# A change to a kernel

A Trainium2 kernel in raw Bass for eight cores. Each change is traced through the code before it is run; then its result is given, and at the end why.

## The inputs

From the reference program:

~~~python
D_MODEL = 2048
BATCH = 4
SEQ = 2048
DEPTH = 1
GRID_W = 64
CTX_LEN = 256
HEAD_DIM = 128
N_Q_HEADS = 12
N_KV_HEADS = 4
Q_PER_KV = N_Q_HEADS // N_KV_HEADS
N_FOURIER_GROUPS = 4
FOURIER_GROUP_DIM = 128
ATTN_WIDTH = N_Q_HEADS * HEAD_DIM
KV_WIDTH = N_KV_HEADS * HEAD_DIM
FOURIER_WIDTH = N_FOURIER_GROUPS * FOURIER_GROUP_DIM
IN_WIDTH = ATTN_WIDTH + 2 * KV_WIDTH + FOURIER_WIDTH
MIX_WIDTH = ATTN_WIDTH + FOURIER_WIDTH
D_FF = 4 * D_MODEL
Q_BLOCK = 128
ROPE_THETA = 10000.0
ROPE_AXIS_DIM = HEAD_DIM // 2
N_MOD = 6
EPS = 1e-6
kernel_name = "hybrid_gqa_fourier_dit_prefix_layer"
def setup_inputs(seed: int = 0) -> dict:
    key = jax.random.key(seed)
    ks = jax.random.split(key, 16)
    f32 = jnp.float32
    n = lambda k, shape, s: jax.random.normal(k, shape, f32) * s
    return {
        "x": n(ks[0], (BATCH, SEQ, D_MODEL), 1.0),
        "c": n(ks[1], (BATCH, D_MODEL), 1.0),
        "ctx": n(ks[2], (BATCH, CTX_LEN, D_MODEL), 1.0),
        "c_ctx": n(ks[3], (D_MODEL,), 1.0),
        "w_ada": n(ks[4], (DEPTH, D_MODEL, N_MOD * D_MODEL), D_MODEL ** -0.5),
        "b_ada": n(ks[5], (DEPTH, N_MOD * D_MODEL), 0.02),
        "norm1_g": 1.0 + n(ks[6], (DEPTH, D_MODEL), 0.02),
        "w_in": n(ks[7], (DEPTH, D_MODEL, IN_WIDTH), D_MODEL ** -0.5),
        "q_norm_g": 1.0 + n(ks[8], (DEPTH, HEAD_DIM), 0.02),
        "k_norm_g": 1.0 + n(ks[9], (DEPTH, HEAD_DIM), 0.02),
        "w_fourier": n(ks[10], (DEPTH, N_FOURIER_GROUPS, FOURIER_GROUP_DIM, FOURIER_GROUP_DIM), FOURIER_GROUP_DIM ** -0.5),
        "w_out": n(ks[11], (DEPTH, MIX_WIDTH, D_MODEL), MIX_WIDTH ** -0.5),
        "norm2_g": 1.0 + n(ks[12], (DEPTH, D_MODEL), 0.02),
        "w_mlp1": n(ks[13], (DEPTH, D_MODEL, D_FF), D_MODEL ** -0.5),
        "w_mlp2": n(ks[14], (DEPTH, D_FF, D_MODEL), D_FF ** -0.5),
        "final_norm_g": 1.0 + n(ks[15], (D_MODEL,), 0.02),
    }
~~~

## The kernel

This version passes the check below. Parts that the changes do not touch are left out, as marked.

~~~python
import heapq
from itertools import chain
import numpy as np
from contextlib import ExitStack
import concourse.bass as bass
import concourse.mybir as mybir
from concourse.bass_utils import run_bass_kernel_spmd
F32 = mybir.dt.float32
BF16 = mybir.dt.bfloat16
ALU = mybir.AluOpType
AF = mybir.ActivationFunctionType
AX = mybir.AxisListType
D = 2048
SEQ = 2048
BATCH = 4
NOWN = 1024
NQH = 12
NKV = 4
EPS = 1e-6
KB = 1024
ENGS = ('pe', 'act', 'dve', 'pool', 'sp')
LAT = {'pe': 0.16, 'act': 0.1, 'dve': 0.108, 'pool': 0.15, 'sp': 0.075}
TAIL = {'pe': 0.164, 'act': 0.12, 'dve': 0.09, 'pool': 0.15, 'sp': 0.0}
DMA_START = 4.5
DMA_RATE = 340e3
DMA_LAT = 2.0
PASSES = 8
class Rec:
    def __init__(self, nc):
        self.nc = nc
        self.ops = []
        self.base = {}
        self.dma_cnt = {}
        self.level = 0.0
        self.lag = 0
    def buf(self, name, off, shape, dt=F32):
        n = int(np.prod(shape))
        t = self.nc.alloc_sbuf_tensor_at(name, [128, n], dt, offset=self.sb0 + off)
        a = t[:, :]
        self.base[a.tensor.name] = ('S', off)
        if len(shape) == 2:
            a = a.rearrange("p (a b) -> p a b", a=shape[0])
        elif len(shape) == 3:
            a = a.rearrange("p (a b c) -> p a b c", a=shape[0], b=shape[1])
        return a
    def spans(self, ap):
# ... lines 47 to 65 left out
        return out
    def add(self, eng, fn, reads=(), writes=(), dur=0.1, dma=None, nbytes=0, level=None, after=(), far=((), ())):
        r = [x for a in reads for x in self.spans(a)] + [('D', i, i + 1) for i in far[0]]
        w = [x for a in writes for x in self.spans(a)] + [('D', i, i + 1) for i in far[1]]
        i = len(self.ops)
        if dma is not None:
            self.dma_cnt[dma] = self.dma_cnt.get(dma, 0) + 16
            ev = ('d', dma, self.dma_cnt[dma])
        else:
            ev = ('c', eng, i)
        self.ops.append(dict(i=i, eng=eng, fn=fn, r=r, w=w, dur=dur, dma=dma, nbytes=nbytes, ev=ev, after=after,
                             prio=(self.level if level is None else level, i + self.lag)))
        return i
    @staticmethod
    def fs(ap):
        n = 1
        for s in ap.shape[1:]:
            n *= s
        return n
    def mms(self, items, level=None, more=False):
        dur = 0.0
        for o, l, r, a, b in items:
# ... lines 88 to 96 left out
        def fn(e):
            for o, l, r, a, b in items:
                ins = e.matmul(o, lhsT=l, rhs=r, start=a, stop=b, skip_group_check=more)
            return ins
        self.add('pe', fn, [x for it in items for x in (it[1], it[2])], [it[0] for it in items], dur, level=level)
    def acc(self, out, pairs, step=4, level=None):
        n = len(pairs)
        for k in range(0, n, step):
            self.mms([(out, l, r, q == 0, q == n - 1) for q, (l, r) in list(enumerate(pairs))[k:k + step]], level)
    def trs(self, items, ident, level=None):
        def fn(e):
            for o, i_ in items:
                ins = e.transpose(out=o, in_=i_, identity=ident)
            return ins
        self.add('pe', fn, [it[1] for it in items] + [ident], [it[0] for it in items], 0.055 * len(items), level=level)
# ... lines 112 to 127 left out
    def tt(self, out, a, b, op, eng='dve', level=None):
        n = self.fs(out)
        if eng == 'dve':
            half = not self.inps(a, b) and all(x.dtype == BF16 for x in (out, a, b))
            dur = (n / (2 if half else 1) + 80 + 58 * self.inps(a, b)) / 960.
        else:
            dur = 0.25 + n * 1.85e-3
        self.add(eng, lambda e: e.tensor_tensor(out=out, in0=a, in1=b, op=op), [a, b], [out], dur, level=level)
    def stt(self, out, a, s, b, op0, op1, level=None):
        self.add('dve', lambda e: e.scalar_tensor_tensor(out=out, in0=a, scalar=s, in1=b, op0=op0, op1=op1),
                 [a, b] + ([] if isinstance(s, float) else [s]), [out], (self.fs(out) + 64 + 58 * self.inps(a, b)) / 960., level=level)
    def ts(self, out, a, s1, s2, op0, op1=None, level=None):
        kw = {} if op1 is None else dict(op1=op1)
        self.add('dve', lambda e: e.tensor_scalar(out=out, in0=a, scalar1=s1, scalar2=s2, op0=op0, **kw),
                 [a] + [s for s in (s1, s2) if s is not None and not isinstance(s, float)], [out],
                 (self.fs(out) / (1 if self.inps(a) else 2) + 64) / 960., level=level)
    def copy(self, out, in_, eng='dve', level=None):
        if eng == 'act':
            self.add('act', lambda e: e.copy(out=out, in_=in_), [in_], [out], 0.051 + self.fs(in_) / 1.2e3, level=level)
        else:
            self.add('dve', lambda e: e.tensor_copy(out=out, in_=in_), [in_], [out], (self.fs(out) + 50) / 960., level=level)
    def inps(self, *aps):
        return any(self.base[a.tensor.name][0] == 'P' for a in aps)
    def memset(self, out, v, eng='dve', level=None):
        self.add(eng, lambda e: e.memset(out, v), [], [out], 0.1, level=level)
    def dma(self, q, out, in_, key, load=True, level=None, after=(), far=((), ())):
        nb = 4 * 128 * (self.fs(out) if load else self.fs(in_))
        return self.add(q, lambda e: e.dma_start(out=out, in_=in_), [] if load else [in_], [out] if load else [],
                        0.55 if q == 'pool' else 0.45, dma=key, nbytes=nb, level=level, after=after, far=far)
# ... lines 157 to 162 left out
        index = {s: {c: k for k, c in enumerate(sorted(cuts[s]))} for s in cuts}
# ... lines 164 to 230 left out
    def list_schedule(self, took):
# ... lines 232 to 251 left out
        while len(order) < len(ops):
            best = None
            for e in ENGS:
# ... lines 255 to 258 left out
                else:
                    continue
                if best is None or t < best[0]:
                    best = (t, e)
            t, e = best
            while pend[e] and pend[e][0][0] <= t:
                _, p, i = heapq.heappop(pend[e])
                heapq.heappush(avail[e], (p, i))
# ... lines 267 to 270 left out
            done = free[e] + TAIL[e]
            if op['dma'] is not None:
                issued[e].append((free[e], i))
                done = free[e] + took[i]
            op['t1'] = done
            order.append(op)
            for q in succ[i]:
                if i not in ops[q]['pre']:
                    est[q] = max(est[q], free[e])
                else:
                    same = ops[q]['eng'] == e and op['dma'] is None
                    to = ops[q]['eng']
                    est[q] = max(est[q], free[e] if same and e == 'pe' else done + (0.1 if same else LAT[to]))
                npred[q] -= 1
                if npred[q] == 0:
                    heapq.heappush(pend[ops[q]['eng']], (est[q], ops[q]['prio'], q))
        return order, issued
    def plan(self):
# ... lines 289 to 296 left out
        for op in self.order:
# ... lines 298 to 301 left out
            for q, hard in op['pre'].items():
                o = self.ops[q]
                if o['dma'] is not None:
                    evs.append((0, o['ev'][1], o['ev'][2], q))
                elif o['eng'] == eng == 'pe':
                    continue
                else:
                    evs.append((1, o['eng'], pos[q], q))
            for kind, a, b, q in sorted(evs, key=lambda x: (x[0], x[1], -x[2])):
                k = ('d', a) if kind == 0 else ('c', a)
                if kn.get(k, -1) >= b:
                    continue
                waits.append((kind, a, b, q))
                kn[k] = b
                if kind == 1:
                    signal.add(q)
                for k2, v in snap[q].items():
                    if kn.get(k2, -1) < v:
                        kn[k2] = v
            op['waits'] = waits
# ... lines 322 to 328 left out
    def emit(self, stack):
# ... lines 330 to 333 left out
        esem = {e: stack.enter_context(nc.semaphore('s_' + e)) for e in ENGS}
        dsem = {k: stack.enter_context(nc.semaphore('d_' + str(k))) for k in self.dma_cnt}
        per = {e: [o for o in self.order if o['eng'] == e] for e in ENGS}
        def run(name, eng):
            for op in per[name]:
# ... lines 339 to 343 left out
                ins = op['fn'](eng)
                if op['dma'] is not None:
                    ins.then_inc(dsem[op['dma']], 16)
                elif op['i'] in self.sig:
                    ins.then_inc(esem[name], 1)
            if name == 'sp':
                for k, v in self.dma_cnt.items():
                    if k.startswith('out'):
                        eng.wait_ge(dsem[k], v)
        with nc.Block() as block:
            @block.tensor
            def _(e):
                run('pe', e)
            @block.scalar
            def _(e):
                run('act', e)
            @block.vector
            def _(e):
                run('dve', e)
            @block.gpsimd
            def _(e):
                run('pool', e)
            @block.sync
            def _(e):
                run('sp', e)
ORDER = [8, 14, 10, 12, 9, 15, 11, 13, 0, 6, 2, 4, 1, 7, 3, 5, 16, 17]
KSEQ = [4, 5, 8, 7, 9, 6, 10, 0, 11, 1, 12, 2, 13, 3, 14, 15, 16, 17]
KORDER = [ORDER[n] for n in KSEQ if n < 16]
NPAIR = 32
GROUPS = [10, 9, 9, 4]
KH = max(GROUPS)
QUADS = (3, 0, 1, 2)
DORDER = [(0, 1, 2, 3, 4, 5, 6, 7), (7, 6, 1, 0, 3, 2, 5, 4), (0, 1, 2, 3, 4, 5, 6, 7)]
STAY = (6, 7)
BETWEEN = {(0, 0): 0, (1, 0): 1, (1, 4): 2, (2, 0): 3}
PARTS = [(0, 0, 512), (1, 0, 256), (1, 256, 384), (1, 384, 512)]
LAST = [[(12, 4, 'pool', 1), (0, 4, 'dve', 2), (4, 4, 'dve', 2), (8, 4, 'dve', 2)],
        [(12, 4, 'pool', 1), (0, 4, 'dve', 2), (4, 4, 'dve', 2), (8, 4, 'dve', 2)],
        [(12, 4, 'pool', 2), (0, 4, 'dve', 4), (4, 4, 'dve', 4), (8, 4, 'dve', 4)],
        [(12, 4, 'pool', 2), (0, 4, 'dve', 4), (4, 4, 'dve', 4), (8, 4, 'dve', 4)]]
CB = {}
CF = {}
def _slots():
    o = 0
    for n, w in (('ident', 128), ('ones', 128), ('selb', 384), ('dft2', 16), ('rr2', 8)):
        CB[n] = (o, w)
        o += w
    CB['_'] = (o, 0)
    o = 0
    for n, w in (('g1', 16), ('g2', 16), ('fg', 16), ('bada', 96), ('c', 32), ('qg', 256), ('kg', 256), ('dmask', 1), ('sgn', 1)):
        CF[n] = (o, w)
        o += w
    CF['_'] = (o, 0)
_slots()
def build_program():
    nc = bass.Bass("TRN2", target_bir_lowering=False)
    R = Rec(nc)
    def din(name, shape, dt=F32):
        return nc.dram_tensor(name, list(shape), dt, kind="ExternalInput").ap()
# ... lines 403 to 409 left out
    w1_d = din("w1", [NPAIR * 128, 4 * 1024])
    w2_d = din("w2", [(len(GROUPS) - 1) * 8 * 128, 4 * KH * 128])
    w2l_d = din("w2l", [128, 16 * 1024])
    wf_d = din("w_f", [128, 512])
# ... lines 414 to 422 left out
    mid_d = nc.dram_tensor("mid", [32 * 128, 512], F32, kind="Internal").ap()
    out_d = nc.dram_tensor("out", [2 * 16 * 128, 512], F32, kind="ExternalOutput").ap()
    with ExitStack() as st:
        slab_bytes = 207 * KB + 768
        st.enter_context(nc.sbuf_tensor("slab", [128, slab_bytes // 4], F32))
        R.sb0 = nc.sbuf_base - slab_bytes
        psum = [st.enter_context(nc.psum_tensor("ps_%d" % b, [128, 512], F32)) for b in range(8)]
        PS = [p[:, :] for p in psum]
        for b in range(8):
            R.base[PS[b].tensor.name] = ('P', b * 2048)
        PSB = [p[:, :].bitcast(BF16) for p in psum]
        o = [0]
        def small(name, shape, dt=F32):
            n = int(np.prod(shape)) * (2 if dt == BF16 else 4)
            b = R.buf(name, o[0], shape, dt)
            o[0] += -(-n // 32) * 32
            return b
# ... lines 440 to 449 left out
        BV = small('bv', [512])
# ... lines 451 to 453 left out
        IDF, RHO = [R.buf(n_, o[0] + 512 * i, [128]) for i, n_ in enumerate(('identf', 'rho'))]
        SQA = small('sqa', [512])
        o_sqa = o[0] - 2 * KB
        assert o[0] <= 11.5 * KB, o[0]
        def cbv(n):
            return cb[:, CB[n][0]:CB[n][0] + CB[n][1]]
        def cfv(n):
            return cf[:, CF[n][0]:CF[n][0] + CF[n][1]]
# ... lines 462 to 465 left out
        qg2, kg2 = cfv('qg'), cfv('kg')
        def at(name, kb, shape, dt=F32):
            return R.buf(name, int((kb - 0.5 if kb < 144 else kb) * KB), shape, dt)
        H = [at('h_%d' % i, 12 + 4 * i, [16, 128], BF16) for i in range(8)]
        WU = at('wu', 60, [16, 512], BF16)
        WV = at('wv', 76, [16, 512], BF16)
        WK = at('wk', 92, [16, 512], BF16)
        WQ = [at('wq_0', 60, [16, 512], BF16), at('wq_1', 44, [16, 512], BF16)]
        Ue = at('ue', 44, [4, 512], BF16)
        Uo = at('uo', 48, [4, 512], BF16)
        HF = [at('hf_%d' % i, 52 + 4 * i, [16, 128], BF16) for i in range(2)]
        qT = [at('qT_%d' % i, kb, [4, 1024], BF16) for i, kb in enumerate((76, 92, 100))]
        mixF = at('mixF', 84, [4, 1024], BF16)
        kT = at('kT', 108, [4, 2304], BF16)
        V = at('v', 126, [18, 4, 130], BF16)
        AD0 = [at('wada_%d' % i, 108 + 8 * i, [16, 256], BF16) for i in range(4)]
        ADM = [at('wadm', 160, [16, 256], BF16)]
        AD1 = [at('wadb_%d' % i, 144 + 8 * i, [16, 256], BF16) for i in range(3)]
        XS = [at('xs_%d' % i, kb, [16, 128]) for i, kb in enumerate((144, 152, 160, 192, 176, 184))]
        XI = [4, 1, 5, 2, 0, 3, 0, 1, 2, 3, 0, 1, 2, 3, 0, 1, 1, 0]
        SQ = [at('sqx_%d' % i, kb, [16, 128], BF16) for i, kb in enumerate((168, 200))]
        Y = [at('y_%d' % i, 176 + 2 * i, [512]) for i in range(4)]
        YL = Y + [at('yl_%d' % i, kb, [512]) for i, kb in enumerate((186, 190, 172, 174))]
        YK = [at('yk_%d' % i, kb, [512]) for i, kb in enumerate((168, 170, 174))]
        T1 = [at('t1_%d' % i, 184 + 2 * i, [512]) for i in range(2)]
        T2 = [at('t2_%d' % i, 188 + 2 * i, [512]) for i in range(2)]
        XB = [at('xb_%d' % i, 192 + i, [512], BF16) for i in range(2)]
        BR = [at('br_%d' % i, 192 + i, [512], BF16) for i in range(2)]
        BRQ = [at('brq_%d' % i, 84 + i, [512], BF16) for i in range(2)]
        BK, BKC, BVD = [at(n, 194 + 2 * i, [512]) for i, n in enumerate(('bk', 'bkc', 'bvd'))]
        BQ = [R.buf('bq_0', o_sqa, [512]), at('bq_1', 196, [512])]
        ROP = [at('rope_%d' % i, 200 + i, [2, 128]) for i in range(2)]
        RQ = [at('ropeq_%d' % i, 198 + 6 * i, [4, 128]) for i in range(2)]
        ROG = [at('ropeg_%d' % i, 202 + i, [256]) for i in range(2)]
        UA = at('ua', 204, [512])
        CT = at('dftc', 144, [4, 512], BF16)
        ST = at('dfts', 148, [4, 512], BF16)
        AB = [at('ab_%d' % i, 156 + i, [512], BF16) for i in range(4)]
        WCS = at('wcs', 204, [3, 4, 128], BF16)
        RR = at('rr', 152, [4, 512], BF16)
        WFT = at('wft', 156, [512])
        CCS = at('ccs', 158, [256])
        PT = [at('pt_%d' % i, (168, 169, 170, 171, 172, 173, 206)[i], [512], BF16) for i in range(7)]
        OT = [at('ot_%d' % i, 174 + i, [4, 128], BF16) for i in range(2)]
        WO = [at('wo_%d' % i, 12 + 16 * i, [16, 512], BF16) for i in range(4)]
        A0 = [at('acc_0', 144, [8, 512]), at('acc_1', 176, [8, 512])]
        A1 = at('acc_2', 108, [16, 512])
        H20 = at('h2_0', 160, [16, 512], BF16)
        H21 = [at('h2_1', 140, [4, 512], BF16), at('h2_2', 192, [12, 512], BF16)]
        SQN = [at('sqn_%d' % i, 204 + i, [512], BF16) for i in range(2)]
        SQB = at('sqb', 206, [512], BF16)
        TMP = [BV, cf[:, CF['qg'][0]:CF['qg'][0] + 512]]
        HSA = at('hs_a', 144, [8, 512], BF16)
        HS1 = at('hs_1', 152, [8, 512], BF16)
        HS2 = at('hs_2', 176, [8, 512], BF16)
        WC = [at('wc_%d' % i, 60 + 8 * i, [4, 8, 128], BF16) for i in range(2)]
        WRAW = [at('wr_%d' % i, 12 + 5 * i, [2, KH, 128], BF16) for i in range(4)]
        WSUM = [at('ws_%d' % i, 32 + 2.5 * i, [KH, 128], BF16) for i in range(4)]
        A2 = [at('a2_%d' % i, kb, [KH, 512], BF16) for i, kb in enumerate((76, 86, 96, 42, 108, 118, 128))]
        AL = at('al', 52, [8, 512], BF16)
        PL = [A2[c][:, KH - 1, :] for c in range(7)] + [AL[:, i, :] for i in range(8)] + [at('al_1', 188, [512], BF16)]
        PLS = [PL[7:11], PL[11:15], PL[0:4], PL[4:7] + PL[15:16]]
        TT = ([at('tt_%d' % i, kb, [512]) for i, kb in enumerate((106, 184, 186, 204))] + TMP + [SQA])
        W2L = [at('wl_%d' % i, kb, [n, 8, 128], BF16) for i, (kb, n) in enumerate(((140, 2), (200, 2), (138, 1), (190, 1), (76, 4), (86, 4), (108, 2)))]
        AR = [at('ar_%d' % i, 60 + 2 * i, [512]) for i in range(8)]
        AF_ = {k: at('accf_%d' % i, kb, [4, 512]) for i, (k, kb) in enumerate((((0, 0), 60), ((1, 0), 68), ((0, 2), 144), ((1, 2), 152),
                                                                            ((0, 1), 160), ((0, 3), 168), ((1, 1), 176), ((1, 3), 192)))}
        TN = [at('tn_%d' % i, 96 + 2 * i, [512]) for i in range(2)]
        def ACCF(tg, d):
            return AF_[tg, d // 4][:, d % 4, :]
        def ACC(tg, d):
            return A1[:, d, :] if tg else A0[d // 8][:, d % 8, :]
        def H2(tg, k):
            if tg == 0:
                return H20[:, k, :]
            return H21[0][:, k, :] if k < 4 else H21[1][:, k - 4, :]
        def rows(t, i, n=128):
            return t[i * n:(i + 1) * n, :]
        cnt = {}
        def rot(name, n):
            cnt[name] = cnt.get(name, -1) + 1
            return cnt[name] % n
        R.level = 0
        R.dma('sp', cf, cf_d[:, :], 'cf')
        R.dma('sp', IDF, idf_d[:, :], 'idf')
        R.dma('pool', cb, cb_d[:, :], 'cb')
        R.memset(shp, 0.0)
# ... lines 553 to 555 left out
        def ada(i, slots, key, dlevel, level, banks, after=(), parts=1):
            m, sub = i // 8, i % 8
            s = rot(key, len(slots))
            w = slots[s]
            kk = 16 // parts
            for q in range(parts):
                d = R.dma('pool', w[:, kk * q:kk * q + kk, :].rearrange("p k n -> p (k n)"), rows(wada_d, i)[:, 256 * kk * q:256 * kk * (q + 1)],
                          '%s%d_%d' % (key, s, q), level=dlevel, after=after)
                after = [d]
            R.level = level
            b = banks[rot('adab', len(banks))]
            R.mms([(PS[b][:, 2 * j:2 * j + 2], w[:, k, 128 * j:128 * (j + 1)], st_[:, k, :], k == 0, k == 15)
                   for j in range(2) for k in range(16)])
# ... lines 569 to 579 left out
        def bias_rows(w, bank, level, br=BR):
            R.level = level
            R.mms([(PS[bank][32 * j:32 * j + 32, :], shp[:, q + j, :], w[:, q + j, :], q == 0, q == 12)
                   for q in range(0, 16, 4) for j in range(4)])
            R.copy(br[0], PS[bank])
            R.tt(br[1], PS[bank], br[0], ALU.subtract)
        def bias_bc(sel, bank, dst, br=BR):
            R.mms([(PS[bank], sel, br[0], True, False), (PS[bank], sel, br[1], False, True)])
            R.copy(dst, PS[bank])
        def bias_col(w, bank, dst, scale):
            R.mms([(PS[bank][:, q:q + 1], w[:, k, q * 128:(q + 1) * 128], shp[:, k, 0:1], k == 0, k == 15)
                   for q in range(4) for k in range(16)])
            R.ts(dst, PS[bank][:, 0:4], scale, None, ALU.mult)
        def load_win(cbk, dst, key, level, after=()):
            for q in range(2):
                after = [R.dma('pool', dst[:, 8 * q:8 * q + 8, :].rearrange("p k n -> p (k n)"),
                               rows(win_d, cbk)[:, 4096 * q:4096 * (q + 1)], '%s_%d' % (key, q), level=level, after=after)]
            return after
        def load_quarter(w, w_d, q, key, level, after):
            return [R.dma('pool', w[:, 4 * q:4 * q + 4, :].rearrange("p k n -> p (k n)"), w_d[:, 2048 * q:2048 * (q + 1)],
                          '%s_%d' % (key, q), level=level, after=after)]
# ... lines 601 to 605 left out
        def evac(out, in_, which, n=2):
            R.copy(out, in_, 'act' if rot(which, n) == 0 else 'dve')
        def head_norm(y, slot, on_act=False):
            t2 = T2[slot]
            c = qst[:, rot('qst', 16), :]
            if on_act:
# ... lines 612 to 620 left out
        def h3(a):
            return a.rearrange("p (h d) -> p h d", h=4)
        def qk(bank, y, rstd, bias, rope, g2, dst, late=False, slot=None, on_act=False):
            if late:
                R.tt(y, y, bias, ALU.add)
            else:
                R.stt(y, PS[bank], rstd, bias, ALU.mult, ALU.add)
            s = rot('t12', 2) if slot is None else slot
            t1, t2, xb = T1[s], T2[s], XB[s]
            rh = head_norm(y, s, on_act)
            if rope is None:
                R.tt(h3(t1), h3(y), g2[:, 0:128].unsqueeze(1).to_broadcast([128, 4, 128]), ALU.mult)
            else:
# ... lines 634 to 648 left out
        def qk_out(xb, dst, tbank):
            R.trs([(PSB[tbank][:, h * 128:(h + 1) * 128], xb[:, h * 128:(h + 1) * 128]) for h in range(4)], ident)
            evac(dst, PSB[tbank][:, 0:512].rearrange("p (h n) -> p h n", h=4), 'evk')
        NF = 6
# ... lines 653 to 679 left out
        NLATE = 8
        def vu(n):
# ... lines 682 to 706 left out
            def proj(w, b, step=4):
                R.acc(PS[b], [(h[:, k, :], w[:, k, :]) for k in range(16)], step)
                return b
# ... lines 710 to 715 left out
            def keys():
# ... lines 717 to 719 left out
                if n < NLATE:
                    R.act(y, PS[b], AF.Copy, scale=rstd)
                def link(slot=None):
                    R.level = 1
                    rope = None
                    if r == 0:
                        c = rot('ropek', 16)
                        assert ORDER[n] == KORDER[c]
                        rope = ROP[c // 2 % 2]
                        if c % 2 == 0:
                            R.dma('sp', rope.rearrange("p k n -> p (k n)"), rows(ropek_d, c // 2), 'rope%d' % (c // 2 % 2))
                        rope = rope[:, c % 2, :]
                    qk(b, y, rstd, BKC if r else BK, rope, kg2, kT[:, :, t * 128:(t + 1) * 128], n < NLATE, slot, True)(7 - rot('tb', 2))
# ... lines 733 to 758 left out
        def load_wq(cbk, level):
            load_win(cbk, WQ[cbk % 2], 'wq%d' % (cbk % 2), level)
# ... lines 761 to 763 left out
        R.level = 1.6
# ... lines 765 to 769 left out
        def mb():
            return 4 + rot('misc', 2)
# ... lines 772 to 817 left out
        def q_block(cbk, pbanks, tbanks, tiles=range(8)):
            w = WQ[cbk % 2]
            bq = BQ[cbk % 2]
            if cbk:
                bias_rows(w, tbanks[rot('tq', len(tbanks))], R.level)
                bias_bc(selb[0], tbanks[rot('tq', len(tbanks))], bq)
            for t in tiles:
                h, rstd = hslot[t]
                b = pbanks[rot('pq', len(pbanks))]
                R.acc(PS[b], [(h[:, k, :], w[:, k, :]) for k in range(16)])
                yield qk(b, Y[rot('yd', 4)], rstd, bq, RQ[t // 4][:, t % 4, :], qg2, qT[cbk][:, :, t * 128:(t + 1) * 128])
        def load_rq(i):
            R.dma('sp', RQ[i].rearrange("p k n -> p (k n)"), ropeq_d[:, 512 * i:512 * (i + 1)], 'ropeq%d' % i)
        load_rq(0)
        load_rq(1)
        R.level = 1.8
# ... lines 834 to 864 left out
        R.level = 2
        SC = float(128) ** -0.5
        late = []
        sides = side()
        AHEAD = 60
# ... lines 870 to 895 left out
            def out(ot=ot, q=q):
                b = 6 + rot('tq', 2)
                R.trs([(PSB[b][:, i * 128:(i + 1) * 128], ot[:, i, :]) for i in range(4)], ident)
                R.copy(q, PSB[b][:, 0:512])
            late.append(out)
        late.pop(0)()
        R.level = 3
# ... lines 903 to 906 left out
        def square_sum(a, i, ps):
            if i == 0:
                R.act(SQA, a, AF.Square)
                return
            sq = SQN[rot('sqn', 2)]
            R.act(sq, a, AF.Square)
            if i < 14:
                R.tt(SQB if i == 13 else SQA, SQA, sq, ALU.add, eng='pool')
            if i == 13:
                R.mms([(ps, ones, SQB, True, False)])
            if i > 13:
                R.mms([(ps, ones, sq, False, i == 15)])
        def rstd_row(ps):
            R.act(ps, ps, AF.Ln, scale=1.0 / D, bias=EPS)
            R.act(ps, ps, AF.Exp, scale=-0.5)
        def mix(k, tg):
            return (qT + [mixF])[k // 4][:, k % 4, tg * 512:(tg + 1) * 512]
        def norm2(tg):
            rstd_row(PS[6 + tg])
            for d in range(16):
                s = rot('tmp', 2)
                tm = TMP[s]
                R.tt(tm, ACC(tg, d), PS[6 + tg], ALU.mult)
                R.act(H2(tg, d), tm, AF.Identity, scale=gs2[:, d:d + 1], bias=modcol[:, 3, d, 0:1])
# ... lines 931 to 939 left out
        R.level = 3
        for tg in range(2):
            for d in (8, 12, 0, 4):
                src = A1[:, d:d + 4, :] if tg else A0[d // 8][:, d % 8:d % 8 + 4, :]
                R.dma('sp', mid_d[(tg * 16 + d) * 128:(tg * 16 + d + 4) * 128, :].rearrange("(g p) n -> p g n", p=128),
                      src, 'ms%d_%d' % (tg, d), load=False, far=((), range(tg * 16 + d, tg * 16 + d + 4)))
        h0, h21 = H20, H21[1]
        B11, B21, B12, B22 = [h0[:, 0:4, :], h0[:, 4:8, :]], [h0[:, 8:12, :], h0[:, 12:16, :]], [H21[0], h21[:, 0:4, :]], [h21[:, 4:8, :], h21[:, 8:12, :]]
        def two(buf):
            return [buf[:, 0:4, :], buf[:, 4:8, :]]
        def combine(dst, a, b, op):
            for d_, a_, b_ in zip(dst, a, b):
                R.tt(d_, a_, b_, op)
        R.ts(ng, modcol[:, 5, :, 0], -1.0, None, ALU.mult)
        R.level = 4
        gcol, ncol = (lambda d: modcol[:, 5, d, 0:1]), (lambda d: ng[:, d:d + 1])
        flat = lambda a: a.rearrange("p k n -> p (k n)")
        def temp():
            return TT[rot('tt', len(TT))]
        def squared(dst, src, tmp):
            R.act(tmp, src, AF.Relu)
            R.act(dst, tmp, AF.Square)
        def slots(j):
            return [A2[c][:, j, :] for c in range(7)]
        def a2_sums(of):
            b11, b22, b12, b21, s1, s2, s3 = of
            R.tt(s2, b11, b12, ALU.add)
            R.tt(s3, b21, b22, ALU.add)
            R.tt(b21, b11, b21, ALU.subtract)
            R.tt(s1, b11, b22, ALU.add)
            R.tt(b12, b22, b12, ALU.subtract)
        for p in range(2):
            R.dma('pool', WC[p].rearrange("p q k n -> p (q k n)"), rows(w1_d, p), 'wc%d' % p)
        combine(two(HSA), B11, B21, ALU.subtract)
        for tg in range(2):
            for p in range(2):
                for f in range(2):
                    b = rot('ab', 6)
                    qd = [QUADS.index(2 * f), QUADS.index(2 * f + 1)]
                    R.acc(PS[b], [(WC[p][:, qd[k // 8], k % 8, :], H2(tg, k)) for k in range(16)])
                    squared(A2[((0, 3), (2, 1))[tg][f]][:, p, :], PS[b], TT[rot('tc', 3)])
# ... lines 981 to 986 left out
        class Unit:
            def __init__(self, n, src, kh, b11, b22, b3, b4, b1, b6, b7):
                self.n, self.src, self.kh = n, src, kh
                self.P, self.Q, self.R = [PS[3 * (n % 2) + i] for i in range(3)]
                self.rhs = dict(m5=b22, m2=b11, m3=b3, m4=b4, m1=b1, m6=b6, m7=b7)
                wa, wb = WRAW[2 * (n % 2)], WRAW[2 * (n % 2) + 1]
                half = lambda w, i: w.rearrange("p a k n -> p (a k n)")[:, i * kh * 128:(i + 1) * kh * 128]
                self.a22, self.a11, self.a12, self.a21 = half(wa, 0), half(wa, 1), half(wb, 0), half(wb, 1)
                self.w = wa, wb
            def load(self, i):
                n = 2 * self.kh * 128
                return R.dma('pool', self.w[i].rearrange("p a k n -> p (a k n)")[:, 0:n], self.src[:, n * i:n * i + n], 'wr%d' % (2 * (self.n % 2) + i))
            def sums(self):
                n = self.kh * 128
                self.s1, self.s5, self.s2 = [flat(WSUM[rot('ws', 4)])[:, 0:n] for _ in range(3)]
                R.tt(self.s1, self.a11, self.a22, ALU.add)
                R.tt(self.s5, self.a11, self.a12, ALU.add)
                R.tt(self.s2, self.a21, self.a22, ALU.add)
                R.tt(self.a12, self.a22, self.a12, ALU.subtract)
                R.tt(self.a21, self.a11, self.a21, ALU.subtract)
            def product(self, bank, w, m, start, stop):
                r = self.rhs[m]
                for k in range(0, self.kh, 4):
                    R.mms([(bank, w[:, i * 128:(i + 1) * 128], r[i], start and i == 0, stop and i == self.kh - 1)
                           for i in range(k, min(k + 4, self.kh))], more=not start)
            def first(self):
                self.s, self.r = temp(), temp()
                self.product(self.P, self.a22, 'm4', True, True)
                R.copy(self.s, self.P, 'act')
            def second(self):
                self.product(self.Q, self.a11, 'm3', True, True)
                R.tt(self.s, self.s, self.Q, ALU.add)
            def mid(self):
                self.product(self.R, self.s1, 'm1', True, True)
                self.take_r()
                self.product(self.P, self.s5, 'm5', False, True)
                self.take_12()
                self.product(self.Q, self.s2, 'm2', False, True)
                self.take_21()
            def last(self):
                self.product(self.P, self.a12, 'm7', False, True)
                self.take_11()
                self.product(self.Q, self.a21, 'm6', False, True)
                self.take_22()
        class Up(Unit):
            def __init__(self, n, pair, dst):
                pick = lambda *parts: [t[:, i, :] for t in parts for i in range(4)]
                self.dst = dst
                super().__init__(n, rows(w1_d, pair), 8, pick(*B11), pick(*B22), pick(*B12), pick(*two(HSA)), pick(*two(HS1)), pick(*two(HS2)), pick(*B21))
            def take_r(self):
                R.copy(self.r, self.R, 'act')
            def take_12(self):
                t = temp()
                R.tt(t, self.P, self.s, ALU.subtract)
                squared(self.dst[2], t, t)
            def take_21(self):
                R.tt(self.s, self.Q, self.s, ALU.subtract)
                squared(self.dst[3], self.s, self.s)
            def take_11(self):
                t = temp()
                R.tt(t, self.r, self.P, ALU.subtract)
                squared(self.dst[0], t, t)
            def take_22(self):
                R.tt(self.r, self.r, self.Q, ALU.subtract)
                squared(self.dst[1], self.r, self.r)
                if len(self.dst) == 7:
                    a2_sums(self.dst)
        class Down(Unit):
            def __init__(self, n, g, d, kh):
                self.d, self.g = d, g
                pick = lambda c: [A2[c][:, i, :] for i in range(kh)]
                super().__init__(n, rows(w2_d, 8 * g + d), kh, *[pick(c) for c in (0, 1, 2, 3, 4, 5, 6)])
                self.spots = [(0, d), (1, d), (0, d + 8), (1, d + 8)]
                self.end = g == len(GROUPS) - 2
                self.at = [ACCF(*k) if self.end else AR[d % 2 * 4 + i] for i, k in enumerate(self.spots)]
                self.col = [f(d + 8 * i) for f in (gcol, ncol) for i in range(2)]
            def fetch(self):
                if self.g == 1 and self.d in STAY:
                    return
                for i, (tg, d) in enumerate(self.spots):
                    t = tg * 16 + d
                    R.dma('sp', self.at[i], rows(mid_d, t), 'al%d' % t if self.end else 'ar%d' % (self.d % 2 * 4 + i), far=((t,), ()))
            def keep(self, i):
                if not self.end and not (self.g == 0 and self.d in STAY):
                    tg, d = self.spots[i]
                    t = tg * 16 + d
                    R.dma('sp', rows(mid_d, t), self.at[i], 'as%d' % (self.d % 2 * 4 + i), load=False, far=((), (t,)))
            def take(self, i, c, src):
                R.stt(self.at[i], src, self.col[c], self.at[i], ALU.mult, ALU.add)
            def take_r(self):
                self.take(0, 0, self.R)
                self.take(3, 1, self.R)
                self.take(1, 2, self.s)
                self.take(2, 3, self.s)
            def take_12(self):
                self.take(1, 0, self.P)
                self.keep(1)
            def take_21(self):
                self.take(2, 1, self.Q)
                self.keep(2)
            def take_11(self):
                self.take(0, 2, self.P)
                self.keep(0)
            def take_22(self):
                self.take(3, 3, self.Q)
                self.keep(3)
        units = []
        base = 0
        plain = NPAIR - GROUPS[-1]
        for g, size in enumerate(GROUPS[:-1]):
            units += [(Up, base + j, slots(j)) for j in range(size) if base + j > 1]
            base += size
            for i, d in enumerate(DORDER[g]):
                if (g, i) in BETWEEN:
                    j = BETWEEN[g, i]
                    units.append((Up, plain + j, PLS[j]))
                units.append((Down, g, d, size))
        made = {}
        def load(i, half):
            if i < len(units):
                if half == 0:
                    made[i] = units[i][0](i, *units[i][1:])
                return made[i].load(half)
        def load_late(k, after=()):
            lo = sum(w.shape[1] for w in W2L[:k])
            n = W2L[k].shape[1]
            R.dma('pool', W2L[k].rearrange("p d j n -> p (d j n)"), w2l_d[:, 1024 * lo:1024 * (lo + n)], 'wl%d' % k, after=after)
        fetched = []
        for i in range(2):
            load(i, 0)
            load(i, 1)
        made[0].sums()
        for i, spec in enumerate(units):
            u = made[i]
            u.first()
            if i:
                made[i - 1].last()
                sent = load(i + 1, 1)
            u.second()
            if i >= len(units) - 5 and i < len(units) - 1:
                load_late(i - len(units) + 5, [sent])
            u.mid()
            if i + 1 < len(units):
                made[i + 1].sums()
            load(i + 2, 0)
            ahead = [j for j in range(i + 1, min(i + 3, len(units))) if units[j][0] is Down][:1]
            if ahead and (spec[0] is Down or ahead[0] == i + 1) and ahead[0] not in fetched:
                fetched.append(ahead[0])
                made[ahead[0]].fetch()
        for k in (4, 5, 6):
            load_late(k)
        made[len(units) - 1].last()
        W2LF = [w[:, i, :, :].rearrange("p j n -> p (j n)") for w in W2L for i in range(w.shape[1])]
        LASTB = [[PLS[i][c] for c in cc for i in range(4)] for cc in ((0, 3), (2, 1))]
        def stage_b(d, tg, lo=0, hi=512):
            bank = 4 + rot('bb', 4)
            R.acc(PS[bank][:, lo:hi], [(W2LF[d][:, j * 128:(j + 1) * 128], LASTB[tg][j][:, lo:hi]) for j in range(8)])
            a = ACCF(tg, d)[:, lo:hi]
            R.stt(a, PS[bank][:, lo:hi], modcol[:, 5, d, 0:1], a, ALU.mult, ALU.add)
        for n, (tg, lo, hi) in enumerate(PARTS):
            w = hi - lo
            for d in range(16):
                R.level = 4
                stage_b(d, tg, lo, hi)
                a = ACCF(tg, d)[:, lo:hi]
                if n == 0:
                    square_sum(a, d, PS[n])
                else:
                    sq = SQN[rot('sqn', 2)][:, lo:hi]
                    R.act(sq, a, AF.Square)
                    R.mms([(PS[n][:, lo:hi], ones, sq, d == 0, d == 15)])
# ... lines 1158 to 1164 left out
            for d0, g, eng, step in LAST[n]:
                grp = lambda d, m: AF_[tg, d // 4][:, d % 4:d % 4 + m, lo:hi]
                for d in range(d0, d0 + g, step):
                    a = grp(d, step)
                    R.tt(a, a, (rp if eng == 'dve' else rb).unsqueeze(1).to_broadcast([128, step, w]), ALU.mult, eng=eng)
                R.dma('sp', out_d[(tg * 16 + d0) * 128:(tg * 16 + d0 + g) * 128, lo:hi].rearrange("(g p) n -> p g n", p=128), grp(d0, g),
                      'out%d' % rot('out', 4), load=False)
        R.emit(st)
    build_program.rec = R
    return nc
def _order(h):
    out = []
    for p in (h, 1 - h):
        k = 2 * np.arange(256) + p
        four = [k, 1024 - k, SEQ - k, 1024 + k]
        if p == 0:
            for a, v in zip(four, (0, 512, 1536, 1024)):
                a[0] = v
        out += four
    return np.concatenate(out)
_CONST_CACHE = {}
def _consts():
# ... lines 1187 to 1190 left out
    inv = 10000.0 ** (-np.arange(0, 64, 2, dtype=np.float64) / 64.0)
    ar = (t // 64)[:, None] * inv[None, :]
    ac = (t % 64)[:, None] * inv[None, :]
    cos = np.concatenate([np.cos(ar), np.cos(ac)] * 2, axis=1)
    sin = np.concatenate([np.sin(ar), np.sin(ac)], axis=1)
    rope = np.concatenate([cos[:, 0:64], sin], axis=1)
    c = np.arange(128)
# ... lines 1198 to 1200 left out
    for h in range(2):
# ... lines 1202 to 1208 left out
        C, S = np.cos(ang), np.sin(ang)
# ... lines 1210 to 1228 left out
        cb[0, o:o + 8] = rr[:, 512:514].reshape(8)
        half.append(dict(dft_c=tab(C), dft_s=tab(S), dft_r=np.ascontiguousarray(rr[:, 0:512].reshape(1, 2048).astype(f)), cb=cb,
                         rope_k=np.ascontiguousarray(rope[order].astype(f).reshape(16, 128, 128)[KORDER].reshape(8, 2, 128, 128).transpose(0, 2, 1, 3).reshape(1024, 256)),
                         rope_q=np.ascontiguousarray(rope[order[0:1024]].astype(f).reshape(8, 128, 128).transpose(1, 0, 2).reshape(128, 1024))))
    _CONST_CACHE.update(half=half, ch=np.ascontiguousarray(ch.astype(f)))
    return _CONST_CACHE
def _in_maps(x, c, ctx, c_ctx, w_ada, b_ada, norm1_g, w_in, q_norm_g, k_norm_g, w_fourier,
             w_out, norm2_g, w_mlp1, w_mlp2, final_norm_g):
    K = _consts()
    f = np.float32
    A = lambda a: np.ascontiguousarray(np.asarray(a, dtype=f))
# ... lines 1240 to 1242 left out
    def cols(w, n):
        w = np.asarray(w, dtype=f)
        return A(w.reshape(16, 128, -1, n).transpose(2, 1, 0, 3)).reshape(-1, 16 * n)
# ... lines 1246 to 1251 left out
    t2 = np.asarray(w_mlp2[0], dtype=f).reshape(NPAIR, 2, 128, 2, 8, 128)
    w2 = np.zeros((len(GROUPS) - 1, 8, 128, 4 * KH * 128), f)
    at = 0
    for g, size in enumerate(GROUPS[:-1]):
        q = t2[at:at + size].transpose(4, 2, 3, 1, 0, 5).reshape(8, 128, 4, size * 128)[:, :, list(QUADS)]
        w2[g, :, :, 0:4 * size * 128] = q.reshape(8, 128, -1)
# ... lines 1258 to 1289 left out
def unpack(results):
    out = np.zeros((BATCH, SEQ, D), np.float32)
    for core in range(8):
        b, h = core // 2, core % 2
        o = np.asarray(results[core]["out"]).reshape(2, 16, 128, 512).transpose(0, 3, 1, 2).reshape(NOWN, D)
        out[b, _order(h)[0:NOWN]] = o
    return out
_PROG = {}
def kernel(**inputs):
    if 'nc' not in _PROG:
        _PROG['nc'] = build_program()
    res = run_bass_kernel_spmd(_PROG['nc'], _in_maps(**inputs), core_ids=list(range(8)))
    return unpack(res.results)
~~~

## The check

Each version is built for the chip and then run in the instruction-level simulator with its race detector on. The run must end, and the outputs must be finite and agree with the reference within bounds. A version can fail by a data race, a semaphore race, a deadlock, NaN or inf, wrong values, a read of memory that it has not written, or a refusal by the build. The simulator fills memory that was never written with NaN and refuses most reads of bytes that still belong to an earlier tile.

## Change 1, to the kernel above

~~~diff
--- before.py
+++ after.py
@@ -375,7 +375,8 @@
 QUADS = (3, 0, 1, 2)
 DORDER = [(0, 1, 2, 3, 4, 5, 6, 7), (7, 6, 1, 0, 3, 2, 5, 4), (0, 1, 2, 3, 4, 5, 6, 7)]
 STAY = (6, 7)
-BETWEEN = {(0, 0): 0, (1, 0): 1, (1, 4): 2, (2, 0): 3}
+PLACE = [(0, 1, 2, 0, 1, 2, 0, 1), (1, 0, 2, 1, 0, 2, 1, 0)]
+BETWEEN = {(1, 0): (2,), (2, 0): (0, 1, 3)}
 PARTS = [(0, 0, 512), (1, 0, 256), (1, 256, 384), (1, 384, 512)]
 LAST = [[(12, 4, 'pool', 1), (0, 4, 'dve', 2), (4, 4, 'dve', 2), (8, 4, 'dve', 2)],
         [(12, 4, 'pool', 1), (0, 4, 'dve', 2), (4, 4, 'dve', 2), (8, 4, 'dve', 2)],
@@ -526,8 +527,8 @@
         PL = [A2[c][:, KH - 1, :] for c in range(7)] + [AL[:, i, :] for i in range(8)] + [at('al_1', 188, [512], BF16)]
         PLS = [PL[7:11], PL[11:15], PL[0:4], PL[4:7] + PL[15:16]]
         TT = ([at('tt_%d' % i, kb, [512]) for i, kb in enumerate((106, 184, 186, 204))] + TMP + [SQA])
-        W2L = [at('wl_%d' % i, kb, [n, 8, 128], BF16) for i, (kb, n) in enumerate(((140, 2), (200, 2), (138, 1), (190, 1), (76, 4), (86, 4), (108, 2)))]
-        AR = [at('ar_%d' % i, 60 + 2 * i, [512]) for i in range(8)]
+        W2L = [at('wl_%d' % i, kb, [n, 8, 128], BF16) for i, (kb, n) in enumerate(((140, 2), (200, 2), (138, 1), (12, 5), (108, 2), (76, 4)))]
+        AR = [at('ar_%d' % i, (60 + 2 * i) if i < 8 else (36 + 2 * i), [512]) for i in range(12)]
         AF_ = {k: at('accf_%d' % i, kb, [4, 512]) for i, (k, kb) in enumerate((((0, 0), 60), ((1, 0), 68), ((0, 2), 144), ((1, 2), 152),
                                                                             ((0, 1), 160), ((0, 3), 168), ((1, 1), 176), ((1, 3), 192)))}
         TN = [at('tn_%d' % i, 96 + 2 * i, [512]) for i in range(2)]
@@ -1058,19 +1059,20 @@
                 super().__init__(n, rows(w2_d, 8 * g + d), kh, *[pick(c) for c in (0, 1, 2, 3, 4, 5, 6)])
                 self.spots = [(0, d), (1, d), (0, d + 8), (1, d + 8)]
                 self.end = g == len(GROUPS) - 2
-                self.at = [ACCF(*k) if self.end else AR[d % 2 * 4 + i] for i, k in enumerate(self.spots)]
+                self.slot = 0 if self.end else 4 * PLACE[g][DORDER[g].index(d)]
+                self.at = [ACCF(*k) if self.end else AR[self.slot + i] for i, k in enumerate(self.spots)]
                 self.col = [f(d + 8 * i) for f in (gcol, ncol) for i in range(2)]
             def fetch(self):
                 if self.g == 1 and self.d in STAY:
                     return
                 for i, (tg, d) in enumerate(self.spots):
                     t = tg * 16 + d
-                    R.dma('sp', self.at[i], rows(mid_d, t), 'al%d' % t if self.end else 'ar%d' % (self.d % 2 * 4 + i), far=((t,), ()))
+                    R.dma('sp', self.at[i], rows(mid_d, t), 'al%d' % t if self.end else 'ar%d' % (self.slot + i), far=((t,), ()))
             def keep(self, i):
                 if not self.end and not (self.g == 0 and self.d in STAY):
                     tg, d = self.spots[i]
                     t = tg * 16 + d
-                    R.dma('sp', rows(mid_d, t), self.at[i], 'as%d' % (self.d % 2 * 4 + i), load=False, far=((), (t,)))
+                    R.dma('sp', rows(mid_d, t), self.at[i], 'as%d' % (self.slot + i), load=False, far=((), (t,)))
             def take(self, i, c, src):
                 R.stt(self.at[i], src, self.col[c], self.at[i], ALU.mult, ALU.add)
             def take_r(self):
@@ -1097,9 +1099,7 @@
             units += [(Up, base + j, slots(j)) for j in range(size) if base + j > 1]
             base += size
             for i, d in enumerate(DORDER[g]):
-                if (g, i) in BETWEEN:
-                    j = BETWEEN[g, i]
-                    units.append((Up, plain + j, PLS[j]))
+                units += [(Up, plain + j, PLS[j]) for j in BETWEEN.get((g, i), ())]
                 units.append((Down, g, d, size))
         made = {}
         def load(i, half):
@@ -1118,22 +1118,26 @@
         made[0].sums()
         for i, spec in enumerate(units):
             u = made[i]
-            u.first()
+            turn = i and spec[0] is Down and units[i - 1][0] is Up and len(units[i - 1][2]) == 7
+            if not turn:
+                u.first()
             if i:
                 made[i - 1].last()
                 sent = load(i + 1, 1)
+            if turn:
+                u.first()
             u.second()
-            if i >= len(units) - 5 and i < len(units) - 1:
-                load_late(i - len(units) + 5, [sent])
+            if i >= len(units) - 4:
+                load_late(i - len(units) + 4, [x for x in (sent,) if x is not None])
             u.mid()
             if i + 1 < len(units):
                 made[i + 1].sums()
             load(i + 2, 0)
-            ahead = [j for j in range(i + 1, min(i + 3, len(units))) if units[j][0] is Down][:1]
-            if ahead and (spec[0] is Down or ahead[0] == i + 1) and ahead[0] not in fetched:
-                fetched.append(ahead[0])
-                made[ahead[0]].fetch()
-        for k in (4, 5, 6):
+            for j in (i + 1, i + 2):
+                if j < len(units) and units[j][0] is Down and j not in fetched:
+                    fetched.append(j)
+                    made[j].fetch()
+        for k in (4, 5):
             load_late(k)
         made[len(units) - 1].last()
         W2LF = [w[:, i, :, :].rearrange("p j n -> p (j n)") for w in W2L for i in range(w.shape[1])]
~~~

### Trace

1. The hunks in order.
 - `PLACE` is new, and `BETWEEN` now maps to tuples: pair 2 before group 1, pairs 0, 1, 3 before group 2.
 - `W2L` goes from seven buffers to six: (140,2), (200,2), (138,1), (12,5), (108,2), (76,4).
 - `AR` grows to 12 tiles; tiles 8 to 11 sit at 36 + 2i, so 52, 54, 56, 58.
 - `Down` gets `self.slot`, used for `at` and for the keys `ar%d` and `as%d`.
 - The unit list takes several late Up units in a row.
 - The loop gains `turn`, which moves `first()` after the previous `last()`; `load_late` starts four units from the end; `fetch` covers i+1 and i+2.
 - The tail loads `W2L` 4 and 5.

2. `W2L` count. The sizes 2+2+1+5+2+4 give 16, matching `W2LF[d]` for d in 0 to 15. `load_late(k)` runs for k = 0..3 at the last four units and for 4 and 5 after, so every buffer is loaded once. The key `wl%d` is used once each. The count closes.

3. `AR` placement. `at` subtracts 0.5 below 144, so tiles 8 to 11 cover 51.5 to 59.5 KB. `AL = at('al', 52, [8, 512], BF16)` is 8 KB at 51.5 to 59.5. The overlap is exact. `PL[7:15]` are the rows of `AL`, so `PLS[0] = PL[7:11]` and `PLS[1] = PL[11:15]` live in `AR[8..11]`. Pairs 0 and 1 must now be written after the last use of `AR[8..11]`, or the values are lost. Both are placed at (2, 0), before group 2, whose units use `ACCF` and not `AR`. Group 1 is the last user of `AR`. Pair 2 goes to `PL[0:4]`, pair 3 to `PL[4:7]` and `al_1`, so neither touches `AL`. In program order the reuse is sound, provided all keeps of group 1 precede. `last()` of the final group 1 Down is issued at the next unit's step, before that unit's `take_11`; pair 0's first write is `take_12` in its `mid()`, after `made[i-1].last()`. The recorder orders by byte spans, as `base` records 'S' and offset.

4. `PLS[2] = PL[0:4]`, the row KH-1 = 9 of `A2[0..3]`, written before group 1. Group 0 has size 10 and reads row 9 of all seven; groups 1 and 2 have size 9, rows 0 to 8. Pair 2 at (1, 0) follows all of group 0 in the list, and the group 1 Up units also precede it. Is group 0's last Down finished with row 9? Its `last()` reads `a12` with m7 and `a21` with m6, and comes at the next unit's step, the first Up of group 1, before that Up writes slot 0. Row 9 is free. Pair 3 to `PL[4:7]`, rows 9 of `A2[4..6]`, likewise. `al_1` at 188 KB is 1 KB, 188 to 189. Previously pair 3 was also at (2, 0); `ACCF` (1,1) at 176 to 184 and (1,3) at 192 to 200 leave it clear; `TT` at 184 and 186 end at 188. Clear.

5. Does anything else write `A2` row 9 or `AL` after? `WSUM` at 32, 34.5, 37, 39.5 of 2.5 KB each ends at 42; `A2[3]` at 42 of 10 KB ends at 52. `A2[4]` 108, `A2[5]` 118, `A2[6]` 128 to 138. These touch `AL` nowhere.

6. `W2L` overlaps. Buffer 3 is (12, 5), 5 × 2 KB = 10 KB, 11.5 to 21.5: exactly `WRAW[0]` and `WRAW[1]` (12 and 17, 5 KB each). It is loaded at i = len−1. Which parity is the last unit? Count: group 0 Ups with base+j > 1: 8; Downs 8; group 1 Ups 9, pair 2 one, Downs 8; group 2 Ups 9, three late Ups, Downs 8. Total 16 + 18 + 20 = 54. The last index 53 is odd and uses `WRAW[2]` and `WRAW[3]`. Unit 52 uses `WRAW[0..1]`; its `last()` is recorded at i = 53 before `load_late(3)`, so the reads of `a12` and `a21` precede. With `load(54, ..)` a no-op, nobody overwrites. Closed.

7. Buffer 4 is (108, 2), 4 KB inside `A2[4]` rows 0 to 3, offset 107.5 to 111.5. Buffer 5 is (76, 4), 8 KB in `A2[0]` rows 0 to 7. `A2[0]` is c = 0, b11 = m2 in `Down`; `A2[4]` is c = 4, m1's... The order is b11, b22, b3, b4, b1, b6, b7 for c 0..6, so c = 4 is b1, read in `mid()`. Unit 53's `mid()` is recorded before the tail. `last()` of unit 53 uses m7 = c6 and m6 = c5, untouched. Row 9 of `A2[0]`, held by pair 2, lies at 75.5 + 9 = 84.5 to 85.5, while buffer 5 ends at 83.5. `A2[4]` row 9 is at 116.5. Safe. Buffers 0, 1, 2 keep the places and the i = len−4.. time: 140 to 144 is 139.5 to 143.5, `wl_2` 137.5 to 139.5, and `A2[6]` ends at 137.5. `wl_1` at 200 to 204; `tt_3` 204. Buffers 0 and 1 belonged to H21 data: `H21[0]` at 140 and `H21[1]` 192 to 204 are Up operands. Units 50 to 52 load buffers 0 to 2; the last Up is index 45. Closed.

8. `sent` at i = 53: `load(54, 1)` returns None because `i < len(units)` is false, so the list is empty, and `after=[]`. Was it defined? `if i:` sets it. At 50, 51, 52 it loads 51, 52, 53: ops. Fine. The missing dependency is replaced by span hazards.

9. `made[i + 1].load(1)`: `load(i+2, 0)` builds unit i+2 at unit i, and `sums` for i+1 follows the load. Does `load(i+2, 0)` overwrite `wa` of unit i? Unit i's `last()` uses a12, a21 in `wb`; `wa` reads are before. Unchanged.

10. `turn`: unit i's `first()` after `last()` of i−1. Banks: P, Q, R of i are `3*(i%2)`, disjoint from i−1. `second()` uses `self.s`, allocated in `first()`. `temp` rotates over `TT`, 7 tiles: the order changes only. Live at once: `s`, `r` of two units plus one temp, fewer than 7. With `turn`, `last()`'s temp precedes s, r. `r` of i−1 allocated up to: s, r, t(11) of i−2, t(12), [next s, r], t(11): seven, as many as `TT` has tiles. Fine. Reason for the move: `first` reads b4 = c3 (`m4`, s-values), which the last Up's `a2_sums` writes in `take_22`. In the old order a BETWEEN unit stood before group 0 and group 1 and 2 Downs. Now group 0's first Down follows Up 8 with a 7-entry dst, so `turn` holds. Group 1: pair 2's Up lies between, dst length 4; the previous Up's `last()` came at pair 2's step, then Down's `first` after. Group 2: same. Without `turn` values would be stale; with it closed.

11. `PLACE` runs. Group 0 order 0..7 with slots 0,1,2,0,1,2,0,1; units 6 and 7 hold slots 0 and 1 (`AR[0..3]`, `AR[4..7]`) and stay. Group 1 order 7,6,1,0,3,2,5,4 with 1,0,2,1,0,2,1,0: d=7 slot 1, d=6 slot 0. Match. d=1 takes slot 2, d=0 slot 1 next, and so on. Fetch at i+2 into the slot of unit i−1: for d=0 (index 3, slot 1, formerly index 0), the fetch is recorded when unit index 1 is done, and index 0's `last()` with keeps was recorded at index 1. So the `AR` write follows the keeps. Group 0 index 3 likewise. Group 1 boundary: fetch of index 2 slot 2 happens at index 0; slot 2's last user was group 0 index 5. Closed.

12. Fetching two ahead against DRAM: group 1 fetches tile d written in group 0, tracked by `far` 'D' spans. Group 2 order 0..7 fetches d=0 after the late Ups at the second Up before; d=4, last in group 1, was kept long before. `ACCF` fetches: (0,0) at 60 to 68 overlays `AR[0..3]`, (1,0) at 68 to 76 overlays `AR[4..7]`. All group 1 keeps precede. But `ACCF` (0,2) at 144, (1,2) at 152, (0,1) at 160 to 168, (0,3) at 168, (1,1) at 176, (1,3) at 192 overlay `HSA` 144 to 152, `HS1` 152 to 160, `H20` 160 to 176, `HS2` 176 to 184 and `H21[1]` 192 to 204, operands of the Up units.

13. Is any fetch for group 2 recorded before the last Up reads them? Down index 46 is the first of group 2; it is fetched at i = 44 (i+2), after unit 44's `mid()`, before unit 45, the last Up, pair 3. Its `spots` are (0,0), (1,0), (0,8), (1,8). `ACCF(0, 8)` is `AF_[0,2]` row 0 at 144 to 146 KB, which is `HSA` row 0 and 1; `ACCF(1, 8)` is 152 to 154, `HS1` rows 0 and 1. Unit 45's `first()` runs m4 on `two(HSA)` and `mid()` runs m1 on `HS1`. Recorded after the fetch, these matmuls read fp32 bytes of `mid` as bf16.

14. Does the old guard show the danger? The old condition `spec[0] is Down or ahead[0] == i + 1` delayed the fetch until the last Up's own `mid()`. The new loop drops it: at i = 44 spec is Up and j = 46 is Down, so `made[46].fetch()` runs. `made[46]` exists, as `load(46, 0)` precedes. Unit 45 at i = 45 then calls `first()` with `self.rhs['m4']` from `HSA`. The recorder's span hazards would order unit 45's reads after the DMA, with no race reported. Unit 45 computes pair 3 with its HSA rows 0 and 1 clobbered.

15. Could a second effect come first? The clobbered rows are fp32 partial residuals; read as bf16, the high halves are ordinary values, but the low halves are random mantissa bits, giving any exponent, including near 1e38 and, for exponent 255, NaN or Inf about once in 256. 512 low halves per partition over 128 partitions make hundreds of such NaN bit patterns per row pair. Matmul contraction spreads each NaN over all output partitions of its column. Columns hit are many: each of 512 columns has 128 elements per row; low halves fall on even columns, with 1/256 odds each, so most even columns get a NaN or Inf.

16. That flows through `squared` (Relu may drop a NaN on the unseen model, Inf squares to Inf) into the outputs through stage B. Huge finite bf16 values near 1e38 also overflow to Inf on squaring. The Down fetch for units 47 at i = 45 comes after unit 45's `mid()`, but unit 45's `last()` then uses m7 = `B21` and m6 for `HS2`. Unit 47's spots (0,1), (1,1), (0,9), (1,9) stay in the rows 60, 68, 144, 152 areas, which `last()` does not read.

17. Ranking. The early fetch into `HSA` and `HS1` is certain on every schedule, since record order fixes it. Slot, `W2L`, `AL` and `turn` reuse all close. The expected symptom is NaN or Inf through the square, ahead of merely wrong finite values; a race is unlikely because the same spans order the accesses.

Verdict before the run: it produces NaN or inf (chance of passing: 4 in 100).

### Result

The version read memory that it had not written, or went out of bounds.

~~~text
RuntimeError: Attempt to read data for sbuf tensor hs_a_164 (id: 128) accessed memory that's potentially conflicting with
  - accf_2_210 (line 38, 
~~~

## Trying a fix

Steps 13 and 14 found this fault. The message's `hs_a_164` is `HSA`, and `accf_2_210` is the tile of `ACCF(0, 8)`, whose fetch by unit 46 is recorded at i = 44, ahead of unit 45's product m4. The message is cut after line 38.

~~~diff
--- before.py
+++ after.py
@@ -1135,5 +1135,5 @@
             load(i + 2, 0)
             for j in (i + 1, i + 2):
-                if j < len(units) and units[j][0] is Down and j not in fetched:
+                if j < len(units) and units[j][0] is Down and j not in fetched and not (made[j].end and units[i + 1][0] is Up):
                     fetched.append(j)
                     made[j].fetch()
~~~

The fetch of unit 46 moves to i = 45, after unit 45's `first()` and `mid()`, the last readers of `HSA` and `HS1`. Unit 47 is fetched there too; unit 45's `last()` still reads `B21` and `HS2` at 168 to 184 KB, which neither fetch touches. Fetches of groups 0 and 1 stay two ahead. The remaining risk is a hidden second fault in the new `AR`, `AL` or `W2L` places, whose recorded orders appear to close. Chance of passing: 87 in 100.

The patched version passed the check.

The run confirms that moving unit 46's fetch cures the refused read; the patched version was not run on a chip. The patch holds back only an `end` fetch, and only while the next unit is an Up. The patch gives up unit 46's second unit of lead; unit 47 keeps it. `Down.fetch` could instead be split, since the first two spots, at 60 to 76 KB, clear `HSA` and `HS1`.

## Why change 1 failed

The stated check decides the case: it refuses most reads of bytes that belong to another tile by then, here the one that the fetch filled. Before the change, `(spec[0] is Down or ahead[0] == i + 1)` held that fetch back to the last Up's own turn.

A chip was not run: the fetch is recorded ahead of the read, so in that order the matmul would take accumulator bytes as bf16. The ordering code is left out.

The trace in hindsight. The trace found the true cause but forecast the wrong symptom. Step 13 decided it, and its unit numbers and addresses hold on recount.

Step 12: "fetches d=0 after the late Ups". It is fetched after unit 44, before unit 45, as step 13 has it.

Step 10: "(`m4`, s-values)". c3 is the `b21` slot, rewritten by `a2_sums`; the s slots are c4 to c6.

Step 7: "keep the places and the i = len−4.. time". The places are kept, the time is not: the old loop began these loads at `len(units) - 5`.

Step 17: "The expected symptom is NaN or Inf". The simulator refused the read.

Steps 14 and 17 lean on the left-out hazard tracking, and steps 15 and 16 on an estimate of bit patterns, not run. The patched version settles that the `AR`, `W2L`, `AL` and `turn` doubts meet no fault in this check.

To carry over. When a change fetches ahead by more units, check for each early fetch whether its destination shares bytes with operands of products still to be recorded, those in the `last()` of a unit already begun included; in this check such a read is refused before wrong numbers show if the bytes belong to another tile by then.
